# A change to a kernel

A Trainium2 kernel in raw Bass. Each change is traced through the code before it is run; then its result is given, and at the end why.

## The inputs

From the reference program:

~~~python
D_MODEL = 1024
BATCH = 1
SEQ = 256
DEPTH = 2
GRID_W = 64
CTX_LEN = 256
N_MIXERS = 4
BLOCK = 128
WINDOW = 128
WIN_HEADS = 16
WIN_KV = 4
WIN_HD = 64
AX_HEADS = 8
AX_KV = 2
AX_HD = 128
ML_HEADS = 4
ML_DK = 128
ML_DV = 256
ML_CHUNK = 128
D_FF = 2816
ROPE_THETA = 10000.0
EPS = 1e-6
NEG = -1e30
DEPTH_2 = 1
HEAD_DIM = 64
N_NSA_HEADS = 8
N_NSA_KV = 2
NSA_GROUP = N_NSA_HEADS // N_NSA_KV
N_FOX_HEADS = 8
D_NSA = N_NSA_HEADS * HEAD_DIM
D_FOX = N_FOX_HEADS * HEAD_DIM
D_MIX = D_NSA + D_FOX
D_KV = N_NSA_KV * HEAD_DIM
D_PROJ = D_NSA + 6 * D_KV + 3 * N_NSA_HEADS + 3 * D_FOX + N_FOX_HEADS
CMP_BLOCK = 32
CMP_STRIDE = 16
CMP_HIDDEN = 128
SEL_BLOCK = 64
SEL_TOPK = 16
WINDOW_2 = 512
Q_BLOCK = 128
N_EXPERTS = 32
TOP_K = 4
D_FF_2 = D_MODEL
SWIGLU_LIMIT = 7.0
SWIGLU_ALPHA = 1.702
PLE_DIM = 256
NEG_2 = -1e30
FORCED_SCORE = 1e9
_drawn_inputs = setup_inputs
def setup_inputs(seed=0):
    out = dict(first_inputs(seed))
    for name, value in second_inputs(seed + 1).items():
        if name != "x":
            out[name + "_2"] = value
    return out
def setup_inputs(seed=0):
    import zlib
    import numpy as np
    out = dict(_drawn_inputs(seed))
    spreads = {}
    factors = {'win_q_norm': 4.206,
     'win_k_norm': 3.993,
     'win_sink': 8.0,
     'pe_cmp_k_2': 3.532,
     'b_router_2': 3.022,
     'b_up_2': 8.0,
     'b_down_2': 8.0,
     'ln_ple_2': 150.082,
     'ln_f_2': 22.85}
    for name, (base, spread) in spreads.items():
        noise = np.random.default_rng([zlib.crc32(name.encode()), seed]).standard_normal(out[name].shape)
        drawn = base * np.exp(spread * noise) if base else spread * noise
        out[name] = jnp.asarray(drawn.astype(out[name].dtype))
    for name, factor in factors.items():
        out[name] = (out[name] * factor).astype(out[name].dtype)
    return out
~~~

## The kernel

This version passes the check below. Parts that the changes do not touch are left out, as marked.

~~~python
from contextlib import ExitStack
import numpy as np
import concourse.bass as bass
from concourse import mybir
F32 = mybir.dt.float32
F32R = mybir.dt.float32r
I32 = mybir.dt.int32
ALU = mybir.AluOpType
ACT = mybir.ActivationFunctionType
AX_X = mybir.AxisListType.X
P = 128
D = 1024
KC = D // P
T = 256
TT = 2 * T
# ... lines 16 to 18 left out
FF = 2816
FC = FF // P
# ... lines 21 to 37 left out
CELL = 2048
CELLS = 6
# ... lines 40 to 74 left out
NORM_GROUPS = {1: 9, 2: 10, 3: 11}
# ... lines 76 to 79 left out
def plan_weights():
# ... lines 81 to 87 left out
    plan["moe"] = dict(first=[None] * CELLS)
    for name, base, items in RUNS:
        if name in ("moe", "gate"):
            at = 0
        at += at % 2 if name == "ada" else 0
        for k in range(base, base + items):
            c = at % CELLS
            loads[c] += name != "moe"
            plan[name]["first"][k] = dict(cell=c, landed=16 * loads[c], before=last[c])
            last[c] = (name, k)
# ... lines 98 to 103 stand in the diff
ROUTE_INV = 4
ROUTE_EXP = 9
ROUTE_CHOSEN = 13
H_HALVES = dict(win_out=0, down0=8, sc_out=16, down1=24, w_out=32)
H_UPDATES = dict(win_out=8, down0=16, sc_out=24, down1=32, w_out=40, moe=48, ple=56)
NORMS = [dict(T=T, shift=True, ready=None), dict(T=T, shift=True, ready=H_UPDATES["win_out"]),
         dict(T=T, shift=True, ready=H_UPDATES["down0"]), dict(T=T, shift=True, ready=H_UPDATES["sc_out"]),
         dict(T=T, shift=False, ready=H_UPDATES["down1"], gain="ln1"),
         dict(T=T, shift=False, ready=None, gain="gn", groups=2),
         dict(T=T, shift=False, ready=H_UPDATES["moe"], gain="ln_ple"),
         dict(T=T, shift=False, ready=H_UPDATES["ple"], gain="ln_f")]
_scaled = _split = 0
for _n, _x in enumerate(NORMS):
# ... lines 117 to 125 left out
def build(nc, wdense, wmoe, small_d, tab_d, tab2_d, x_d, ctx_d, p_d, wg_d, wr_d, bup_d, bdown_d, out_d):
    with ExitStack() as stack:
        def sb(name, shape, dt=F32):
            return stack.enter_context(nc.sbuf_tensor(name, shape, dt))
        def sem(name):
            return stack.enter_context(nc.semaphore(name))
# ... lines 132 to 136 left out
        A = sb("A", [P, 11264])
        A_at = nc.sbuf_base - 11264 * 4
        W = sb("W", [P, 3072])
        sq = sb("sq", [P, 2, TT])
        rstd = sb("rstd", [P, TT])
# ... lines 142 to 147 left out
        eps = sb("eps", [P, 1])
# ... lines 149 to 152 left out
        ps = stack.enter_context(nc.psum_tensor("ps", [P, 8, 512], F32))
# ... lines 154 to 177 left out
        aL_both = placed("aL_both", ring_at + 4 * (CELLS + 4) * CELL, 2 * KC * T)[:].rearrange("p (i c t) -> p i c t", i=2, c=KC)
        aL_hi, aL_lo = aL_both[:, 0], aL_both[:, 1]
# ... lines 180 to 203 left out
        def wait(e, s, value):
            if not isinstance(value, int) or value > 0:
                e.wait_ge(s, value)
# ... lines 207 to 220 left out
        rq, nrq, nsink, q_rt = rstd[:, 0:32], rstd[:, 32:64], rstd[:, 64:80], rstd[:, 96:128]
        ff = A[:, 0:FC * TT].rearrange("p (c t) -> p c t", c=FC)
        qk_proj, qk_sq, qk_ss, q_root = sem("qk_proj"), sem("qk_sq"), sem("qk_ss"), sem("q_root")
# ... lines 224 to 230 stand in the diff
        att_s, att_l, att_nm = sem("att_s"), sem("att_l"), sem("att_nm")
# ... lines 232 to 248 stand in the diff
            return W[:, (kind * 2 + b) * T:(kind * 2 + b + 1) * T]
        def used(name, k):
# ... lines 251 to 254 left out
            if name in ("win_out", "sc_in", "sc_out"):
                return dict(win_out=wo_out, sc_in=sc_proj, sc_out=sc_out)[name], 2 * k + 2
            if name in ("up0", "up1"):
                return ffn_at(int(name[-1]), "up", 2 * k + 2)
            if name in ("down0", "down1"):
                return ffn_at(int(name[-1]), *(("fed", k + 1) if k < 9 else ("right" if k == 9 else "down", KC)))
# ... lines 261 to 317 left out
        root_taken, norm_wide = sem("root_taken"), sem("norm_wide")
        x_gained, x_sq, x_acc = (sem(n) for n in ("x_gained", "x_sq", "x_acc"))
        x_acc_at = sq[:, 0, 0:T]
        ADDED_CHUNKS = {1: KC - 1, 2: 5, 3: KC - 1, 4: 5}
# ... lines 322 to 464 left out
        def _(sp):
# ... lines 466 to 497 left out
            for name, base, items in RUNS[:RUNS.index(("w_in", 0, 11))]:
                run(name, base, items)
                if (name, base) == ("qkv", 2):
                    sp.dma_start(hT[:, :, T:TT], ctx_d).then_inc(ctx_in, 16)
# ... lines 502 to 504 left out
            sp.wait_ge(*ffn_at(1, "down", KC))
# ... lines 506 to 517 left out
            sp.dma_start(hT[:, :, T:TT], wdense[PLAN["w_ple"]["source"]].rearrange("p (k n) -> p k n", k=KC)).then_inc(p_in, 16)
            def pair_fed(m):
                return 2 * (m + 1)
            def expert_weights():
# ... lines 522 to 529 left out
                for p in range(1, TURNING):
# ... lines 531 to 533 left out
                    for m in range(MPAIRS):
# ... lines 535 to 537 left out
                        if s >= 0:
                            sp.wait_ge(moe["fed"], 2 * (s + (s >= APART) + 1))
                        load_pair(m, e, pair_slot(main, p, m))
                with sp.Fori(TURNING, NE) as p:
                    e = sp.value_load(order[0:1, bass.ds(p, 1)], min_val=0, max_val=NE - 1)
                    for m in range(MPAIRS):
                        sp.wait_ge(moe["fed"], p * MCELLS + pair_fed(m) - MCELLS)
                        load_pair(m, e, m)
            def more_weights():
                def again(p, x):
                    e = sp.value_load(order[0:1, bass.ds(x, 1)], min_val=0, max_val=NE - 1)
                    for m in range(MPAIRS):
                        sp.wait_ge(moe["fed"], since(more, "fed") + p * MCELLS + pair_fed(m) - MCELLS)
                        load_pair(m, e, m)
                sp.wait_ge(split_lo, split_count("gate", 0))
                sp.wait_ge(split_hi, split_count("gate", 1))
                for k in range(2, 4):
                    sp.wait_ge(landed[k], PLAN["gate"]["first"][k]["landed"])
                passes(sp, more, again)
                sp.wait_ge(moe["fed"], since(more, "fed") + NE * LATER * MCELLS)
                for k in range(4):
                    sp.dma_start(ring[:, k * CELL:(k + 1) * CELL], wdense[PLAN["gate"]["source"] + k]).then_inc(landed[k], 16)
# ... lines 560 to 562 left out
            for n, (a, b) in enumerate(OUT_PARTS):
# ... lines 564 to 567 left out
        def _(pool):
            def dup_keys():
                for t in range(2):
                    pool.wait_ge(qk_rope, 24 + 3 * (t + 1))
                    pool.wait_ge(k_scaled, t + 1)
                    for g in range(2 * t, 2 * t + 2):
                        for half in range(2):
                            pool.tensor_copy(kd[64 * half:64 * half + 64, g * TT:(g + 1) * TT],
# ... lines 576 to 583 stand in the diff
                    pool.wait_ge(norm_sq, 8 * n + c + 1)
                    if c >= 2:
# ... lines 586 to 617 left out
        def _(act):
# ... lines 619 to 640 left out
            def norm(n, src=None, before=lambda: None, early={}):
# ... lines 642 to 655 left out
                act.activation(rstd[:, 0:width], ps[:, x["bank"], 0:width], ACT.Sqrt, bias=eps[:, 0:1]).then_inc(norm_root, 1)
                before()
                if x["split"]:
                    layer, which = n // 2, n % 2
                    for c in range(KC):
                        act.wait_ge(norm_scaled, x["scaled0"] + c + 1)
                        shift = dict(bias=mod[:, 48 * layer + 24 * which + c, 0:1]) if x["shift"] else {}
                        act.activation(aL_hi[:, c, :], aL[:, c, :], ACT.Identity if x["shift"] else ACT.Copy, **shift).then_inc(norm_hi, 1)
                        if c == 1 and n in NORM_GROUPS:
                            ada_copy(NORM_GROUPS[n])
            def window_qkv():
                def ctx_square(c):
                    if c >= 4:
                        act.wait_ge(ctx_sum, c - 3)
                    act.activation(sq4[:, c % 4, :], hT[:, c, T:TT], ACT.Square).then_inc(ctx_sq, 1)
                def ctx_rounds(*chunks):
                    for c in chunks:
                        act.wait_ge(ctx_scaled, c + 1)
                        act.activation(ctx_hi[:, c, :], ctx_f[:, c, :], ACT.Identity, bias=mod[:, c, 1:2]).then_inc(ctx_rounded, 1)
                def query(t):
# ... lines 676 to 679 left out
                    act.activation(qall[:, t, :], qk_bank(t)[:, 0:T], ACT.Copy, scale=qg[:]).then_inc(q_gained, 1)
# ... lines 681 to 683 left out
                def key_root(j):
                    act.wait_ge(qk_ss, 9 + j)
# ... lines 686 to 692 stand in the diff
                act.wait_ge(ctx_in, 16)
                for c in range(4):
# ... lines 695 to 713 left out
                act.activation(q_rt, ps[:, 2, 0:32], ACT.Sqrt, bias=eps[:, 0:1]).then_inc(q_root, 1)
# ... lines 715 to 721 left out
            def win_attention():
                def exps(c):
                    for b in range(2):
                        st = stats[:, 32 * (c % 2):32 * (c % 2) + 32]
                        act.wait_ge(att_nm, 2 * c + b + 1)
                        for s in range(2):
                            L = winL(c, b)[:, s, :]
# ... lines 729 to 731 left out
                        act.activation(st[:, 12 + 2 * b:14 + 2 * b], st[:, 4 + 2 * b:6 + 2 * b], ACT.Exp,
                                       bias=vec("sink", 2 * c + b, 2 * c + b + 1)).then_inc(att_e, 1)
# ... lines 734 to 743 left out
                def finish(c):
                    act.wait_ge(att_o, c + 1)
                    act.activation(aL_hi[:, c, :], ps[:, 6, 0:T], ACT.Copy).then_inc(norm_hi, 1)
# ... lines 747 to 758 left out
            def ffn(L):
                up, down = f"up{L}", f"down{L}"
                def rounded(j):
# ... lines 762 to 771 stand in the diff
                    if j == 0:
                        round_item(up, 2)
                    for s in range(1 if j == FC - 1 else 0, 2):
# ... lines 775 to 781 stand in the diff
                    if j >= FC - 2:
                        round_item(down, j + 2 - FC)
                    if j == FC - 2:
                        center(FC - 1, 0)
                    if j >= 1:
                        rounded(j - 1)
                rounded(FC - 1)
                for k in range(2, 11):
                    round_item(down, k)
            def short_conv():
                def mixed(n):
                    act.wait_ge(sc_mix, n + 1)
                    act.activation(sc_hi[:, n, :], A[:, n * T:(n + 1) * T], ACT.Copy).then_inc(norm_hi, 1)
                for n in range(KC):
                    b = n % 2
                    for k in sc_due(n):
# ... lines 798 to 810 stand in the diff
                for k in range(1, 3):
                    round_item("sc_out", k)
            def block2_in():
                for f in range(16):
# ... lines 815 to 827 left out
                    elif f < 12:
                        act.activation(q2[:, f % 4, f // 4 - 1, :], src, ACT.Copy, scale=QSCALE).then_inc(in_copied, 1)
# ... lines 830 to 837 left out
            def gates2():
                act.wait_ge(tm_proj, 5)
                act.wait_ge(gate_x, 1)
                act.activation(gates, gate_logits[:, :, 0:24], ACT.Exp, scale=-1.0).then_inc(gate_a, 1)
                act.activation(gtmp[:, 16:32], gtmp[:, 0:16], ACT.Abs).then_inc(gate_a, 1)
                act.wait_ge(gate_a, 2)
                act.activation(gtmp[:, 32:48], gtmp[:, 16:32], ACT.Exp, scale=-1.0).then_inc(gate_a, 1)
# ... lines 845 to 847 left out
                act.activation(gtmp[:, 48:64], gtmp[:, 32:48], ACT.Ln, bias=1.0).then_inc(gate_a, 1)
# ... lines 849 to 859 left out
            def attention2():
# ... lines 861 to 873 left out
                def finish(n):
                    c, kind = kind_units[n]
                    if kind >= 2:
                        act.wait_ge(b_o, n + 1)
                        act.activation(aL[:, c + 4 * (kind - 2), :], ps[:, 4 + kind, 0:T], ACT.Square).then_inc(norm_sq, 1)
                        act.activation(oT2[:, c + 4 * (kind - 2), :], ps[:, 4 + kind, 0:T], ACT.Copy).then_inc(b_out, 1)
# ... lines 880 to 890 left out
                for n in range(2, 14):
# ... lines 892 to 900 left out
                    if n == 12:
                        act.wait_ge(norm_sum, 8 * 5 + 4)
                        act.activation(rstd[:, 0:2], ps[:, 0, 0:2], ACT.Sqrt, bias=eps[:, 0:1], scale=2.0).then_inc(root_taken, 1)
            def norm_out():
                act.wait_ge(norm_sum, 8 * 5 + 8)
                act.activation(rstd[:, 2:4], ps[:, 1, 0:2], ACT.Sqrt, bias=eps[:, 0:1], scale=2.0).then_inc(norm_root, 1)
# ... lines 907 to 909 left out
            def route():
# ... lines 911 to 924 left out
                for i in range(4):
                    act.wait_ge(x_turned, i + 1)
                    act.activation(xt_pairs[:, i // 2, i % 2], ps[:, 2 + i, :].rearrange("p (c i r) -> p c i r", c=4, r=2), ACT.Copy,
                                   scale=tok_inv[:, i // 2:i // 2 + 1]).then_inc(x_ready, 1)
# ... lines 929 to 1021 left out
            def ple():
# ... lines 1023 to 1052 left out
                act.activation(last_rt, ps[:, 4, T:T + 2], ACT.Sqrt, bias=eps[:, 0:1]).then_inc(norm_root, 1)
# ... lines 1054 to 1056 left out
            def gained(c):
                act.activation(aL[:, c, :], hT[:, c, 0:T], ACT.Copy, scale=vec("ln_f", c, c + 1)).then_inc(x_gained, 1)
# ... lines 1059 to 1081 left out
        def _(dve):
            def constants():
                dve.memset(conds, 0.0).then_inc(conds_ready, 1)
                dve.memset(eps[:], EPS).then_inc(mod_ready, 1)
                dve.wait_ge(consts_in, 32)
                dve.tensor_scalar(qg[:], vec("q_gain"), QSCALE, None, ALU.mult).then_inc(mod_ready, 1)
            def modulation(g):
                dve.wait_ge(ada_turned, g + 1)
                dve.tensor_reduce(ada_sums.rearrange("p (b m) -> p b m", b=4),
                                  ps[:, ADA_BANK[g], :].rearrange("p (b t m) -> p b m t", b=4, t=4)[:, :, 0:4], AX_X, ALU.add).then_inc(mod_ready, 1)
# ... lines 1092 to 1116 left out
            def invert(n):
                cols = slice(0, 2 if n else T)
                dve.wait_ge(norm_root, n + 1)
                dve.reciprocal(rstd[:, cols], rstd[:, cols]).then_inc(norm_inv, 1)
            def norm(n, src=None, first=None):
# ... lines 1122 to 1124 left out
                def scale(c):
                    gain = ag[:, n, c, 0:1] if n < 4 else vec(x["gain"], c, c + 1)
                    factor = rstd[:, 0:T] if n == 0 else ps[:, SPREAD_BANK[n] + c * G // KC, 0:T]
                    dve.scalar_tensor_tensor(out=aL[:, c, :], in0=src[:, c, 0:T], scalar=gain, in1=factor,
                                             op0=ALU.mult, op1=ALU.mult).then_inc(norm_scaled, 1)
                def split(c):
                    parts = out_both if n == 5 else aL_both
                    hi, lo = parts[:, 0, c, :].bitcast(F32), parts[:, 1, c, :]
                    dve.wait_ge(norm_hi, x["split0"] + c + 1)
                    if x["shift"]:
                        dve.scalar_tensor_tensor(out=lo, in0=aL[:, c, :], scalar=mod[:, 48 * (n // 2) + 24 * (n % 2) + c, 0:1], in1=hi,
                                                 op0=ALU.add, op1=ALU.subtract).then_inc(norm_lo, 1)
# ... lines 1137 to 1143 stand in the diff
                if n == 0:
                    dve.wait_ge(norm_inv, 1)
                else:
                    dve.wait_ge(norm_wide, n)
                for c in range(KC + 1):
                    if n == 5 and c == 4:
                        dve.wait_ge(norm_wide, n + 1)
                    if c < KC:
                        scale(c)
                    if c == 0 and first:
                        split_item(*first)
                    if n == 5 and c == 1:
                        dve.wait_ge(norm_root, n + 1)
                        dve.reciprocal(rstd[:, 2:4], rstd[:, 2:4]).then_inc(norm_inv, 1)
                    if c >= 1 and x["split"]:
                        split(c - 1)
            def window_qkv():
# ... lines 1161 to 1188 left out
                rope(1)
                rope(2)
# ... lines 1191 to 1197 stand in the diff
                ctx_scale(0, 1, 2)
                split_item("qkv", QKV_ORDER[4])
# ... lines 1200 to 1218 left out
            def win_attention():
# ... lines 1220 to 1237 left out
                def sums(c):
# ... lines 1239 to 1244 left out
                    for b in range(2):
                        for s in range(2):
                            L = winL(c, b)[:, s, :]
                            dve.tensor_scalar(L, L, st[:, 20 + 2 * b + s:21 + 2 * b + s], None, ALU.mult).then_inc(att_p, 1)
                def rest(c):
                    dve.wait_ge(norm_hi, NORMS[0]["split1"] + c + 1)
                    dve.tensor_tensor(aL_lo[:, c, :], ps[:, 6, 0:T], aL_hi[:, c, :].bitcast(F32), ALU.subtract).then_inc(norm_lo, 1)
# ... lines 1252 to 1277 left out
            def down_residual(L, gate):
                for n in range(KC):
                    dve.wait_ge(*ffn_at(L, "right", n + 1))
                    residual_half(n, 1, gate, h_half)
                for n in range(KC):
                    dve.wait_ge(*ffn_at(L, "down", n + 1))
                    dve.wait_ge(h_half, H_HALVES["down0" if L == 0 else "down1"] + n + 1)
                    residual_half(n, 0, gate, h_updated)
            def first_two(n, name):
# ... lines 1287 to 1290 left out
                modulation(NORM_GROUPS[n])
            def ffn(L, after):
                up, down = f"up{L}", f"down{L}"
# ... lines 1294 to 1314 stand in the diff
                        split_item(down, j + 2 - FC)
                    if j >= 1:
                        rest(j - 1)
                rest(FC - 1)
                for k in range(2, 11):
                    split_item(down, k)
                dve.wait_ge(mod_ready, modulated(NORM_GROUPS[2 * L + 1]))
                down_residual(L, 48 * L + 40)
                split_half(after, 0, 0)
# ... lines 1324 to 1329 stand in the diff
                for n in range(KC):
                    b = n % 2
# ... lines 1332 to 1344 stand in the diff
                    dve.wait_ge(sc_shift, 2 * n + 1)
                    dve.scalar_tensor_tensor(out=o[:, 0:T - 1], in0=cu[:, 1:T], scalar=w(2), in1=o[:, 0:T - 1],
# ... lines 1347 to 1355 stand in the diff
                for k in range(2):
                    split_item("sc_out", k)
                dve.wait_ge(mod_ready, modulated(NORM_GROUPS[2]))
                residual(sc_out, 48 + 16, {2: ("sc_out", 2), 4: ("sc_out", 3), KC: ("up1", 0)}, H_HALVES["sc_out"])
            def block2_in():
                dve.tensor_reduce(add_tiles, ident.rearrange("p (t m) -> p m t", t=4), AX_X, ALU.add).then_inc(cmp_tiles, 1)
# ... lines 1362 to 1380 left out
            def attention2():
# ... lines 1382 to 1408 left out
                def decays():
                    dve.wait_ge(cmp_turned, 3)
                    for h in range(2):
                        rows = slice(64 * h, 64 * h + 4)
                        dve.tensor_copy(decay[rows, :], ps[rows, 6, T:TT]).then_inc(gate_x, 1)
# ... lines 1414 to 1432 left out
                def cmp_sums():
                    den, safe, inv, scale = (cmp_st[:, k, :] for k in (1, 2, 3, 4))
# ... lines 1435 to 1448 left out
                    dve.tensor_tensor(flat, flat, scale.unsqueeze(2).broadcast_to([P, 16, 16]), ALU.mult).then_inc(c_p, 1)
# ... lines 1450 to 1454 left out
                def scores(n):
                    c, kind = kind_units[n]
# ... lines 1457 to 1461 left out
                    for h in range(2):
                        dve.memset(st[:, 30 + h:31 + h], 0.0)
                        for s in range(2):
                            nk = (s + 1) * P
                            bias = table2("causal", s * T, s * T + nk) if kind == 3 else slopes[:, 2 * c + h, T - nk:T]
# ... lines 1467 to 1469 left out
                def sums(n):
                    c, kind = kind_units[n]
# ... lines 1472 to 1475 left out
                    scale = st[:, 12:16]
                    if kind < 3:
                        scale = st[:, 16:20]
                        gate = gates.rearrange("p s (c h k) -> p c k h s", c=4, h=2)[:, c, kind]
                        bstep(dve.tensor_tensor(scale.rearrange("p (h s) -> p h s", h=2), st[:, 12:16].rearrange("p (h s) -> p h s", h=2), gate, ALU.mult))
                        bown()
                    for h in range(2):
                        for s in range(2):
                            Lu = L2(n, h, s, 0, (s + 1) * P)
                            dve.tensor_scalar(Lu, Lu, scale[:, 2 * h + s:2 * h + s + 1], None, ALU.mult).then_inc(b_p, 1)
# ... lines 1486 to 1504 left out
            def plain_residual(signal, halves):
                for n in range(KC):
                    h = hT[:, n, 0:T]
                    dve.wait_ge(signal, n + 1)
                    dve.tensor_tensor(h, ps[:, n, T:TT], h, ALU.add).then_inc(h_half, 1)
                    dve.wait_ge(h_half, halves + n + 1)
                    dve.tensor_tensor(h, ps[:, n, 0:T], h, ALU.add).then_inc(h_updated, 1)
            def route():
# ... lines 1513 to 1516 left out
                def own():
                    dve.wait_ge(route_x, n[0])
# ... lines 1519 to 1525 stand in the diff
                dve.wait_ge(route_proj, 1)
                for s in range(2):
# ... lines 1528 to 1620 left out
            def experts(M, n_route=None):
# ... lines 1622 to 1637 left out
                def extra_glu(p, j):
                    g, l, bank = m_gl2[:, :, 0, :], m_gl2[:, :, 1, :], (4, 6)[j]
# ... lines 1640 to 1791 left out
        def _(pe):
# ... lines 1793 to 1798 left out
            def split_tile(out, name, k, half, a_hi, a_lo, signal=None):
                n, b, cols = split_count(name, k), split_buf(name, k), slice(half * P, half * P + P)
                pe.wait_ge(split_hi, n)
                for c in range(KC):
                    pe.matmul(out, wd_hi[:, b, c, cols], a_hi[:, c, :], start=(c == 0), stop=False)
                    pe.matmul(out, wd_hi[:, b, c, cols], a_lo[:, c, :], start=False, stop=False)
                pe.wait_ge(split_lo, n)
                for c in range(KC):
                    mm = pe.matmul(out, wd_lo[:, b, c, cols], a_hi[:, c, :], start=False, stop=(c == KC - 1))
                if signal is not None:
                    mm.then_inc(signal, 1)
            def halves(n):
                return ps[:, n, :].rearrange("p (i t) -> p i t", i=2)
            def wide_tile(bank, name, k, half, parts, signal):
                n, b, cols = split_count(name, k), split_buf(name, k), slice(half * P, half * P + P)
                pe.wait_ge(split_hi, n)
                for c in range(KC):
                    pe.matmul(halves(bank), wd_hi[:, b, c, cols], parts[:, :, c, :], start=(c == 0), stop=False)
                pe.wait_ge(split_lo, n)
                for c in range(KC):
                    mm = pe.matmul(ps[:, bank, T:TT], wd_lo[:, b, c, cols], parts[:, 0, c, :], start=False, stop=(c == KC - 1))
                mm.then_inc(signal, 1)
            def first_tiles(outs, name, items, signal, turn=None, wide=False):
                x = NORMS[dict(qkv=0, up0=1, sc_in=2, up1=3, w_in=4, w_out=5, gate=6)[name]]
                a = out_both if name == "w_out" else aL_both
                tiles = [(outs[2 * i + half], k, split_buf(name, k), slice(half * P, half * P + P))
                         for i, k in enumerate(items) for half in range(2)]
                for c in range(KC):
                    pe.wait_ge(norm_lo, x["split0"] + c + 1)
                    for out, k, b, cols in tiles:
                        if c == 0:
                            pe.wait_ge(split_hi, split_count(name, k))
                        if wide:
                            pe.matmul(halves(out), wd_hi[:, b, c, cols], a[:, :, c, :], start=(c == 0), stop=False)
                        else:
                            pe.matmul(out, wd_hi[:, b, c, cols], a[:, 0, c, :], start=(c == 0), stop=False)
                            pe.matmul(out, wd_hi[:, b, c, cols], a[:, 1, c, :], start=False, stop=False)
                    if c == 2 and turn is not None:
                        ada_turn(turn)
                for out, k, b, cols in tiles:
                    pe.wait_ge(split_lo, split_count(name, k))
                    for c in range(KC):
                        mm = pe.matmul(ps[:, out, T:TT] if wide else out, wd_lo[:, b, c, cols], a[:, 0, c, :], start=False, stop=(c == KC - 1))
                    mm.then_inc(signal, 1)
# ... lines 1843 to 1887 left out
            def first_sums():
                for c in range(KC):
                    pe.wait_ge(norm_sq, c + 1)
                    pe.matmul(ps[:, NORMS[0]["bank"], 0:T], table("mean"), sq4[:, c % 4, :], start=(c == 0), stop=(c == KC - 1)).then_inc(norm_sum, 1)
# ... lines 1892 to 1901 left out
            def norm(n):
                bank, last = NORMS[n]["bank"], ADDED_CHUNKS[n]
                def sums():
                    for c in range(last, KC - 1):
                        pe.wait_ge(norm_sq, 8 * n + c + 1)
                        token_sums(bank, aL[:, c, :], c == last, False).then_inc(norm_sum, 1)
                    pe.wait_ge(x_acc, added(n + 1))
                    token_sums(bank, sq4[:, 3, :], last == KC - 1, False).then_inc(norm_sum, last)
                    pe.wait_ge(norm_sq, 8 * n + KC)
                    token_sums(bank, aL[:, KC - 1, :], False, True).then_inc(norm_sum, 1)
# ... lines 1912 to 1924 left out
            def window_qkv():
# ... lines 1926 to 1945 left out
                def ctx_sums(*chunks):
                    for c in chunks:
                        pe.wait_ge(ctx_sq, c + 1)
                        pe.matmul(ps[:, 6, 0:T], table("mean"), sq4[:, c % 4, :], start=(c == 0), stop=(c == KC - 1)).then_inc(ctx_sum, 1)
                def key_half(j, s):
                    bank = qk_bank(8 + j)[:, s * T:(s + 1) * T]
# ... lines 1952 to 1986 left out
                pe.wait_ge(q_gained, 8)
                key_half(1, 0)
# ... lines 1989 to 1995 stand in the diff
                rotate(8)
                pe.wait_ge(mod_ready, modulated(max(QKV_GROUPS.values())))
# ... lines 1998 to 2000 left out
            def win_attention():
                def scores(c):
                    g = c // 2
                    for b in range(2):
                        half = slice(64 * b, 64 * b + 64)
# ... lines 2006 to 2051 left out
            def project(name, parts, split0, signal, after):
# ... lines 2053 to 2060 left out
                for half in range(2):
                    for c in range(KC):
                        mm = pe.matmul(ps[:, half, T:TT], wd_lo[:, b, c, half * P:half * P + P], parts[:, 0, c, :], start=False,
                                       stop=(c == KC - 1))
                    mm.then_inc(signal, 1)
                for n in range(2, KC):
                    wide_tile(n, name, n // 2, n % 2, parts, signal)
# ... lines 2068 to 2080 stand in the diff
                    hi, lo = (w[:, b].rearrange("p k n -> p (k n)").rearrange("p (k n) -> p k n", k=2) for w in (wd_hi, wd_lo))
                    pe.wait_ge(split_hi, split_count(down, j))
                    if j < 10:
                        for group in ((2, 3, 6, 7), (4, 5, 0, 1)) if j == 0 else (range(KC),):
                            for k in range(2):
                                kk = 2 * j + k
# ... lines 2087 to 2093 stand in the diff
                            for k in range(2):
                                mm = pe.matmul(ps[:, n, T:TT], lo[:, k, n * P:(n + 1) * P], ff_hi[:, 2 * j + k], start=False,
                                               stop=(j == 9 and k == 1))
                            if j == 9:
                                mm.then_inc(ffn_sem["right"], 1)
                        if j < 9:
                            mm.then_inc(ffn_sem["fed"], 1)
                    else:
                        pe.wait_ge(*ffn_at(L, "act_lo", FC))
                        pe.wait_ge(split_lo, split_count(down, j))
                        for n in range(KC):
                            pe.wait_ge(h_half, H_HALVES[down] + n + 1)
                            for k in range(2):
                                kk, cols = 2 * j + k, slice(n * P, (n + 1) * P)
                                pe.matmul(ps[:, n, 0:T], hi[:, k, cols], ff_hi[:, kk], start=False, stop=False, skip_group_check=True)
                                pe.matmul(ps[:, n, 0:T], hi[:, k, cols], ff_lo[:, kk], start=False, stop=False, skip_group_check=True)
                                mm = pe.matmul(ps[:, n, 0:T], lo[:, k, cols], ff_hi[:, kk], start=False, stop=(k == 1), skip_group_check=True)
# ... lines 2111 to 2122 stand in the diff
            def block2_in():
                copied = [4, 8, 12, 16] + list(range(17, 29))
                pe.wait_ge(gw_in, 32)
                first_tiles([ps[:, t, 0:T] for t in range(4)], "w_in", (0, 1), in_proj)
                f = 4
                for item in range(2, 11):
                    if item in (2, 9, 10):
                        bank = {2: 4, 9: 5, 10: 6}[item]
                        split_tokens([ps[:, bank, s * T:(s + 1) * T] for s in range(2)], "w_in", item, aL_hi, aL_lo, tm_proj)
# ... lines 2132 to 2179 left out
            def attention2():
                def scores(n):
                    c, kind = kind_units[n]
# ... lines 2183 to 2216 left out
                def outputs(n):
                    c, kind = kind_units[n]
                    bank = 7 if kind == 3 else 6
# ... lines 2220 to 2322 left out
            def experts(M):
# ... lines 2324 to 2389 left out
                def up(j, p, more_to_come=False):
# ... lines 2391 to 2405 left out
                def down(kh, p, more_to_come=False):
# ... lines 2407 to 2596 left out
    return np.stack(tiles, axis=2).reshape(D, -1)
# ... lines 2598 to 2635 left out
def lay_out(i):
# ... lines 2637 to 2679 left out
    up = i["w_up_2"][0].reshape(NE, 2, 4, P, 2, 4, 256).transpose(0, 5, 1, 3, 2, 4, 6).reshape(NE, 8, P, CELL)
    down = i["w_down_2"][0].reshape(NE, 2, 4, P, 2, 512).transpose(0, 1, 4, 3, 2, 5).reshape(NE, 4, P, CELL)
# ... lines 2682 to 2703 left out
~~~

## The check

Each version is built for the chip and then run in the instruction-level simulator with its race detector on. The run must end, and the outputs must be finite and agree with the reference within bounds. A version can fail by a data race, a semaphore race, a deadlock, NaN or inf, wrong values, a read of memory that it has not written, or a refusal by the build. The simulator fills memory that was never written with NaN and refuses most reads of bytes that still belong to an earlier tile.

## Change 1, to the kernel above

~~~diff
--- before.py
+++ after.py
@@ -98,6 +98,7 @@
             at += 1
         at %= CELLS
     return plan, source
+SC_SUMS = 3 * KC
 SPLIT_STAGES = ("qkv", "win_out", "up0", "down0", "sc_in", "sc_out", "up1", "down1", "w_in", "w_out", "gate")
 PLAN, DENSE_ITEMS = plan_weights()
 SPLIT_ITEMS = [(name, k) for name in SPLIT_STAGES for k in (QKV_ORDER if name == "qkv" else range(PLAN[name]["items"]))]
@@ -224,7 +225,7 @@
         q_inv, q_gained, qk_rot, qk_rope = sem("q_inv"), sem("q_gained"), sem("qk_rot"), sem("qk_rope")
         k_root, k_inv, k_scaled = sem("k_root"), sem("k_inv"), sem("k_scaled")
         qk_bank = lambda t: ps[:, (0, 1, 5, 3, 0, 1, 5, 0, 5, 0)[t], :]
-        ctx_in, ctx_sq, ctx_sum, ctx_root = sem("ctx_in"), sem("ctx_sq"), sem("ctx_sum"), sem("ctx_root")
+        ctx_in, ctx_sq, ctx_sum = sem("ctx_in"), sem("ctx_sq"), sem("ctx_sum")
         ctx_inv, ctx_scaled, ctx_rounded, ctx_split = sem("ctx_inv"), sem("ctx_scaled"), sem("ctx_rounded"), sem("ctx_split")
         sq4 = sq[:].rearrange("p b (h t) -> p (b h) t", h=2)
         v_proj, v_ready, kd_ready = sem("v_proj"), sem("v_ready"), sem("kd_ready")
@@ -232,17 +233,25 @@
         att_e, att_inv, att_p, att_t = sem("att_e"), sem("att_inv"), sem("att_p"), sem("att_t")
         att_pt, att_o = sem("att_pt"), sem("att_o")
         wo_out = sem("wo_out")
-        FFN_COUNTS = dict(up=2 * FC, center=2 * FC, shift=4 * FC, silu=FC, act=FC, act_hi=FC, act_lo=FC, fed=9, right=KC, down=KC)
+        FFN_COUNTS = dict(up=2 * FC, center=2 * FC, shift=2 * FC, shift_value=4 * FC, silu=FC, act=FC, act_hi=FC, act_lo=FC, fed=9, right=KC, down=KC)
         ffn_sem = {k: sem("ffn_" + k) for k in FFN_COUNTS}
         def ffn_at(L, name, value):
             return ffn_sem[name], FFN_COUNTS[name] * L + value
-        sc_proj, sc_c, sc_cu, sc_center = sem("sc_proj"), sem("sc_c"), sem("sc_cu"), sem("sc_center")
+        sc_proj, summed, sc_cu, sc_center = sem("sc_proj"), sem("summed"), sem("sc_cu"), sem("sc_center")
         sc_shift, sc_mix, sc_out = sem("sc_shift"), sem("sc_mix"), sem("sc_out")
+        def up_summed(L, value):
+            return summed, (2 * FC + SC_SUMS) * L + value
+        def sc_summed(value):
+            return summed, 2 * FC + value
         def ffn_buf(kind, b):
             o = (kind * 2 + b) * T
             return W[:, o:o + T]
         def ffn_bank(j, s):
-            return ps[:, 2 * (j % 3) + s, 0:T]
+            return 2 * (j % 3) + s
+        def ffn_up(s):
+            return ffn_buf(3, s)
+        TAPS = ((0, slice(1, T), slice(0, T - 1)), (2, slice(0, T - 1), slice(1, T)))
+        tap_of_value = rstd[:, T:TT]
         def conv(L, tap, s):
             return vec("conv", (L * 3 + tap) * 2 * FC + s * FC, (L * 3 + tap) * 2 * FC + (s + 1) * FC)
         def sc_buf(kind, b):
@@ -576,8 +585,14 @@
                                              kn[64 * (g % 2):64 * (g % 2) + 64, t, :]).then_inc(kd_ready, 1)
             def ffn(L):
                 for j in range(FC):
+                    pool.wait_ge(*ffn_at(L, "center", j * 2 + 2))
+                    value = ffn_buf(1, j % 2)
+                    for i, (tap, to, of) in enumerate(TAPS):
+                        pool.tensor_scalar(tap_of_value[:, to], ffn_up(1)[:, of], conv(L, tap, 1)[:, j:j + 1], None, ALU.mult).then_inc(ffn_sem["shift_value"], 1)
+                        pool.wait_ge(*ffn_at(L, "shift_value", 4 * j + 2 * i + 1))
+                        pool.tensor_tensor(value[:, to], value[:, to], tap_of_value[:, to], ALU.add).then_inc(ffn_sem["shift_value"], 1)
+                        pool.wait_ge(*ffn_at(L, "shift_value", 4 * j + 2 * i + 2))
                     pool.wait_ge(*ffn_at(L, "silu", j + 1))
-                    pool.wait_ge(*ffn_at(L, "shift", j * 4 + 4))
                     pool.tensor_tensor(ff[:, j, T:TT], ffn_buf(2, j % 2), ffn_buf(1, j % 2), ALU.mult).then_inc(ffn_sem["act"], 1)
             def norm_squares(n):
                 for c in range(1, ADDED_CHUNKS[n]):
@@ -686,7 +701,7 @@
                     act.activation(rt[:, j, :], ps[:, (3, 1)[j], :], ACT.Sqrt, bias=eps[:, 0:1]).then_inc(k_root, 1)
                 def ctx_root_():
                     act.wait_ge(ctx_sum, 8)
-                    act.activation(rstd[:, T:TT], ps[:, 6, 0:T], ACT.Sqrt, bias=eps[:, 0:1]).then_inc(ctx_root, 1)
+                    act.activation(rstd[:, T:TT], ps[:, 6, 0:T], ACT.Sqrt, bias=eps[:, 0:1]).then_inc(root_taken, 1)
                 query(0)
                 query(1)
                 round_item("qkv", QKV_ORDER[2])
@@ -762,10 +777,10 @@
                     act.wait_ge(*ffn_at(L, "act", j + 1))
                     act.activation(ff_hi[:, j], ff[:, j, T:TT], ACT.Copy).then_inc(ffn_sem["act_hi"], 1)
                 def center(j, s):
-                    act.wait_ge(*ffn_at(L, "up", j * 2 + s + 1))
+                    act.wait_ge(*up_summed(L, j * 2 + s + 1))
                     if j >= 2:
                         act.wait_ge(*ffn_at(L, "act", j - 1))
-                    act.activation(ffn_buf(s, j % 2), ffn_bank(j, s), ACT.Copy, scale=conv(L, 1, s)[:, j:j + 1]).then_inc(ffn_sem["center"], 1)
+                    act.activation(ffn_buf(s, j % 2), ffn_up(s), ACT.Copy, scale=conv(L, 1, s)[:, j:j + 1]).then_inc(ffn_sem["center"], 1)
                 bring_in(ACT.Silu, L)
                 for j in range(FC):
                     b = j % 2
@@ -775,7 +790,7 @@
                         center(j, s)
                     if j == 0:
                         round_item(up, 3)
-                    act.wait_ge(*ffn_at(L, "shift", j * 4 + 2))
+                    act.wait_ge(*ffn_at(L, "shift", j * 2 + 2))
                     act.activation(ffn_buf(2, b), ffn_buf(0, b), ACT.Silu).then_inc(ffn_sem["silu"], 1)
                     if 1 < j < FC - 2:
                         round_item(up, j + 2)
@@ -798,13 +813,11 @@
                         round_item("sc_in", k)
                     if n >= 1:
                         mixed(n - 1)
-                    act.wait_ge(sc_proj, 3 * n + 1)
-                    if n >= 2:
-                        act.wait_ge(sc_mix, n - 1)
-                    act.activation(sc_buf(0, b), ps[:, 3 * b, 0:T], ACT.Copy).then_inc(sc_c, 1)
                     if n in SC_BETWEEN:
                         round_item("sc_in", SC_BETWEEN[n])
                     act.wait_ge(sc_cu, n + 1)
+                    if n >= 2:
+                        act.wait_ge(sc_mix, n - 1)
                     act.activation(sc_buf(2, b), sc_buf(1, b), ACT.Copy, scale=vec("sc_conv", 8 + n, 9 + n)).then_inc(sc_center, 1)
                 round_item("sc_out", 0)
                 mixed(KC - 1)
@@ -1137,7 +1150,7 @@
                     else:
                         dve.tensor_tensor(lo, aL[:, c, :], hi, ALU.subtract).then_inc(norm_lo, 1)
                 if n == 5:
-                    dve.wait_ge(root_taken, 1)
+                    dve.wait_ge(root_taken, 2)
                     dve.reciprocal(rstd[:, 0:2], rstd[:, 0:2]).then_inc(norm_inv, 1)
                 elif n > 0:
                     invert(n)
@@ -1191,7 +1204,7 @@
                 modulation(QKV_GROUPS[3])
                 split_item("qkv", QKV_ORDER[3])
                 rope(3)
-                dve.wait_ge(ctx_root, 1)
+                dve.wait_ge(root_taken, 1)
                 dve.reciprocal(rstd[:, T:TT], rstd[:, T:TT]).then_inc(ctx_inv, 1)
                 rope(4)
                 dve.wait_ge(ctx_inv, 1)
@@ -1294,21 +1307,25 @@
                 def rest(j):
                     dve.wait_ge(*ffn_at(L, "act_hi", j + 1))
                     dve.tensor_tensor(ff_lo[:, j], ff[:, j, T:TT], ff_hi[:, j].bitcast(F32), ALU.subtract).then_inc(ffn_sem["act_lo"], 1)
-                def shifts(j):
+                def sums_and_shifts(j):
                     for s in range(2):
-                        y, c = ffn_bank(j, s), ffn_buf(s, j % 2)
-                        dve.wait_ge(*ffn_at(L, "center", j * 2 + s + 1))
-                        dve.scalar_tensor_tensor(out=c[:, 1:T], in0=y[:, 0:T - 1], scalar=conv(L, 0, s)[:, j:j + 1], in1=c[:, 1:T],
+                        dve.wait_ge(*ffn_at(L, "up", j * 2 + s + 1))
+                        if j >= 1:
+                            dve.wait_ge(*(ffn_at(L, "shift_value", 4 * j) if s else ffn_at(L, "shift", 2 * j)))
+                        dve.tensor_reduce(ffn_up(s), ps[:, ffn_bank(j, s), :].rearrange("p (i t) -> p t i", i=2), AX_X, ALU.add).then_inc(summed, 1)
+                    dve.wait_ge(*ffn_at(L, "center", j * 2 + 1))
+                    gate = ffn_buf(0, j % 2)
+                    for i, (tap, to, of) in enumerate(TAPS):
+                        dve.scalar_tensor_tensor(out=gate[:, to], in0=ffn_up(0)[:, of], scalar=conv(L, tap, 0)[:, j:j + 1], in1=gate[:, to],
                                                  op0=ALU.mult, op1=ALU.add).then_inc(ffn_sem["shift"], 1)
-                        dve.wait_ge(*ffn_at(L, "shift", j * 4 + 2 * s + 1))
-                        dve.scalar_tensor_tensor(out=c[:, 0:T - 1], in0=y[:, 1:T], scalar=conv(L, 2, s)[:, j:j + 1], in1=c[:, 0:T - 1],
-                                                 op0=ALU.mult, op1=ALU.add).then_inc(ffn_sem["shift"], 1)
+                        if i == 0:
+                            dve.wait_ge(*ffn_at(L, "shift", j * 2 + 1))
                 split_item(up, 2)
                 for j in range(FC):
                     if j < FC - 1:
-                        shifts(j)
+                        sums_and_shifts(j)
                     if j == FC - 2:
-                        shifts(FC - 1)
+                        sums_and_shifts(FC - 1)
                     if 0 < j < FC - 2:
                         split_item(up, j + 2)
                     if j >= FC - 2:
@@ -1324,6 +1341,8 @@
                 if L == 0:
                     split_half(after, 0, 1)
             def short_conv():
+                def both_halves(out, bank):
+                    dve.tensor_reduce(out, ps[:, bank, :].rearrange("p (i t) -> p t i", i=2), AX_X, ALU.add).then_inc(summed, 1)
                 def rest(n):
                     dve.wait_ge(norm_hi, NORMS[2]["split1"] + n + 1)
                     dve.tensor_tensor(sc_lo[:, n, :], A[:, n * T:(n + 1) * T], sc_hi[:, n, :].bitcast(F32), ALU.subtract).then_inc(norm_lo, 1)
@@ -1332,13 +1351,16 @@
                     for k in sc_due(n):
                         split_item("sc_in", k)
                     w = lambda tap: vec("sc_conv", 8 * tap + n, 8 * tap + n + 1)
-                    dve.wait_ge(sc_c, n + 1)
+                    cu, o = sc_buf(1, b), sc_buf(2, b)
+                    dve.wait_ge(sc_proj, 3 * n + 1)
+                    both_halves(sc_buf(0, b), 3 * b)
                     dve.wait_ge(sc_proj, 3 * n + 2)
                     if n >= 2:
                         dve.wait_ge(sc_center, n - 1)
                         dve.wait_ge(sc_shift, 2 * (n - 1))
-                    cu, o = sc_buf(1, b), sc_buf(2, b)
-                    dve.tensor_tensor(cu, ps[:, 3 * b + 1, 0:T], sc_buf(0, b), ALU.mult).then_inc(sc_cu, 1)
+                    both_halves(cu, 3 * b + 1)
+                    dve.wait_ge(*sc_summed(3 * n + 2))
+                    dve.tensor_tensor(cu, cu, sc_buf(0, b), ALU.mult).then_inc(sc_cu, 1)
                     dve.wait_ge(sc_center, n + 1)
                     dve.scalar_tensor_tensor(out=o[:, 1:T], in0=cu[:, 0:T - 1], scalar=w(0), in1=o[:, 1:T],
                                              op0=ALU.mult, op1=ALU.add).then_inc(sc_shift, 1)
@@ -1347,9 +1369,11 @@
                                              op0=ALU.mult, op1=ALU.add).then_inc(sc_shift, 1)
                     if n in SC_BETWEEN:
                         split_item("sc_in", SC_BETWEEN[n])
+                    dve.wait_ge(sc_proj, 3 * n + 3)
+                    both_halves(sc_buf(3, b), 3 * b + 2)
                     dve.wait_ge(sc_shift, 2 * n + 2)
-                    dve.wait_ge(sc_proj, 3 * n + 3)
-                    dve.tensor_tensor(A[:, n * T:(n + 1) * T], ps[:, 3 * b + 2, 0:T], o, ALU.mult).then_inc(sc_mix, 1)
+                    dve.wait_ge(*sc_summed(3 * n + 3))
+                    dve.tensor_tensor(A[:, n * T:(n + 1) * T], sc_buf(3, b), o, ALU.mult).then_inc(sc_mix, 1)
                     if n >= 1:
                         rest(n - 1)
                 rest(KC - 1)
@@ -1519,7 +1543,7 @@
                 step(dve.memset(lgx[:, :, NE:NE + 8], -3e38))
                 step(dve.memset(pos[:, :, PASSES:PASSES + 1], -1.0))
                 step(dve.tensor_copy(expert_of, table("slot", 0, NE)))
-                dve.wait_ge(root_taken, 2)
+                dve.wait_ge(root_taken, 3)
                 step(dve.reciprocal(tok_inv, tok_rt))
                 assert n[0] == ROUTE_INV
                 own()
@@ -1989,7 +2013,7 @@
                 key_half(0, 1)
                 key_half(1, 1)
                 key_sums(0)
-                pe.wait_ge(ctx_root, 1)
+                pe.wait_ge(root_taken, 1)
                 values(0)
                 key_sums(1)
                 values(1)
@@ -2068,13 +2092,13 @@
                 norm(after)
             def ffn(L):
                 up, down = f"up{L}", f"down{L}"
-                first_tiles([ps[:, t, 0:T] for t in range(4)], up, (0, 1), ffn_sem["up"], NORM_GROUPS[2 * L + 1])
+                first_tiles(range(4), up, (0, 1), ffn_sem["up"], NORM_GROUPS[2 * L + 1], wide=True)
                 for j in range(2, FC):
                     if j >= 3:
-                        pe.wait_ge(*ffn_at(L, "shift", 4 * (j - 2)))
+                        pe.wait_ge(*up_summed(L, 2 * (j - 2)))
                     for s in range(2):
-                        split_tile(ffn_bank(j, s), up, j, s, aL_hi, aL_lo, ffn_sem["up"])
-                pe.wait_ge(*ffn_at(L, "shift", 4 * (FC - 2)))
+                        wide_tile(ffn_bank(j, s), up, j, s, aL_both, ffn_sem["up"])
+                pe.wait_ge(*up_summed(L, 2 * (FC - 2)))
                 pe.wait_ge(mod_ready, modulated(NORM_GROUPS[2 * L + 1]))
                 for j in range(11):
                     b = split_buf(down, j)
@@ -2087,7 +2111,7 @@
                                 pe.wait_ge(*ffn_at(L, "act_lo", kk + 1))
                                 for n in group:
                                     if kk == 0 and n in (4, 0):
-                                        pe.wait_ge(*ffn_at(L, "shift", 4 * (FC - 1 if n else FC)))
+                                        pe.wait_ge(*up_summed(L, 2 * (FC - 1 if n else FC)))
                                     pe.matmul(halves(n), hi[:, k, n * P:(n + 1) * P], ff_both[:, :, kk], start=(kk == 0), stop=False)
                         pe.wait_ge(split_lo, split_count(down, j))
                         for n in range(KC):
@@ -2111,12 +2135,12 @@
                             mm.then_inc(ffn_sem["down"], 1)
                 norm(2 * L + 2)
             def short_conv():
-                first_tiles([ps[:, t, 0:T] for t in range(4)], "sc_in", (0, 1), sc_proj, NORM_GROUPS[2])
+                first_tiles(range(4), "sc_in", (0, 1), sc_proj, NORM_GROUPS[2], wide=True)
                 for n in range(4, 24):
                     m, kind = n // 3, n % 3
                     if m >= 2 and kind == 0:
-                        pe.wait_ge(sc_mix, m - 1)
-                    split_tile(ps[:, 3 * (m % 2) + kind, 0:T], "sc_in", n // 2, n % 2, aL_hi, aL_lo, sc_proj)
+                        pe.wait_ge(*sc_summed(3 * (m - 1)))
+                    wide_tile(3 * (m % 2) + kind, "sc_in", n // 2, n % 2, aL_both, sc_proj)
                 pe.wait_ge(sc_mix, KC - 1)
                 pe.wait_ge(mod_ready, modulated(NORM_GROUPS[2]))
                 project("sc_out", sc_both, NORMS[2]["split1"], sc_out, 3)
~~~

### Trace

1. Hunks in order.
 - `SC_SUMS = 3 * KC` = 24 is new.
 - `ctx_root` goes and its increment moves onto `root_taken`. The later waits become 2 and 3, and the DVE and PE context waits become `root_taken` 1.
 - `shift` drops to 2*FC per layer and `shift_value` (4*FC) is new. `sc_c` goes and `summed` is new.
 - `ffn_bank` now returns an integer. `ffn_up(s)` is W columns 1536+256s. `tap_of_value` is `rstd[:, T:TT]`.
 - Pool takes over the value-side taps.
 - ACT centres from `ffn_up`. ACT loses the `sc_c` copy and keeps the `sc_mix` wait.
 - DVE reduces both bank halves in ffn and in short_conv.
 - PE uses wide tiles, and its bank-release waits move to `summed`.

2. Semaphore counts. Two names are added and two removed, so the total number is unchanged. `summed` gets 2 per j over FC=22, which is 44 for layer 0. The short convolution adds 3 per n over 8, which is 24, and layer 1 starts at 68. `up_summed(1, v)` = 68+v and `sc_summed(v)` = 44+v, so both match. DVE alone increments `summed`.

3. Does `root_taken` still mean the right event? The printed ACT increments are the context root (1) and the n==12 root in attention2 (2), then the route root. DVE waits 1 in window_qkv, 2 in norm 5 and 3 in route. The route increment lies in lines left out; the old wait for 2 there implies exactly one. All are on ACT in program order, so the shift by one is consistent.

4. What do the wide tiles compute? `halves(bank)` receives hi·[hi, lo] as two 256-column halves, 512 fp32 in all, which is exactly one bank. The first matmul has start and covers the whole bank. lo·hi is then added into `T:TT`. `"p (i t) -> p t i"` reduced over X yields half0+half1, which is all three products. The DVE input is one PSUM tensor and the output is fp32 SBUF, so it is legal. `first_tiles(range(4), ...)` passes integers, and `halves(out)` and `ps[:, out, T:TT]` take integers.

5. Could `T:TT` of banks 0..5 hold something live? The modulation read spans an ADA bank, its `T:TT` half included, in the first 4 of every 32 columns. The down phase waits `mod_ready` before its first write, which suggests the ADA bank is not among 0..5; the `ADA_BANK` and `SPREAD_BANK` tables are left out. The Trainium skill's PSUM page says start clears the written bits of the whole bank and that engines collide by bank and quadrant. The old half-bank tiles would therefore already have been exposed to most sharing of this kind.

6. PSUM release in ffn. Tile j uses banks 2(j%3) and +1.
 - For j=3, PE waits `up_summed` 2, the sums of j=0. For j=10 it waits 16, through j=7. For j=21 it waits 38, through j=18. Each is the tile three earlier.
 - Before down, 2*20=40 covers j=19 (banks 2,3), so group 2,3,6,7 is free.
 - n=4 waits 42 (j=20, banks 4,5) and n=0 waits 44 (j=21, banks 0,1). ACT no longer reads these banks in ffn.

7. `ffn_up` has only one copy per s. Can DVE overwrite it under a reader?
 - s=0, trip j, waits `shift` 2j, so both gate taps of j-1 are complete. Those taps waited for center 2(j-1)+1, so ACT's read is complete too. The tail keeps the center order: center(21,0) comes at ACT j=20, after center(20,1).
 - s=1 waits `shift_value` 4j, which means all four Pool steps of j-1. Pool began them after center 2j, ACT's read of value j-1. Both copies are held.
 - Trip 0 has no wait. In layer 1 its previous users belong to short_conv, and the sc_out residual and norm chain precede the up tiles.

8. Pool steps on trip j. `tensor_scalar` writes `tap_of_value` and increments to 4j+1; Pool waits for it, adds in place to 4j+2 and waits, then repeats for tap 2 to 4j+3 and 4j+4.
 - Every read after write has its completion wait, as do the rewrite of `tap_of_value` and the final multiply.
 - Tap 0 takes 0:T-1 into 1:T and tap 2 takes 1:T into 0:T-1, as the old code did. No cell is read before its write: slice 1:256 is written and read, then 0:255.
 - All operands are SBUF fp32, so no PSUM operand reaches Pool.
 - The removed `shift` 4j+4 wait covered value taps (now waited on Pool) and gate taps. ACT's silu waits `shift` 2j+2 and Pool waits silu, so the gate side holds too.

9. Is `rstd[:, T:TT]` free in ffn? Its printed user is the context root, inverted on DVE and consumed in window_qkv, long before. `invert(n)` with n>0 takes columns 0:2, norm 5 also inverts 2:4, and `rq`, `nrq`, `nsink` and `q_rt` lie below column 128. No printed line reads 256:512 during ffn.

10. Value buffer `ffn_buf(1, j%2)`. ACT center j≥2 waits act j-1, so Pool's product of j-2 is complete. Silu's output buffer gets the same cover. DVE now touches only the gate buffer; its second tap waits `shift` 2j+1.

11. Can the new ring DVE → ACT → Pool → DVE stall?
 - DVE sum(j,1) needs Pool taps j-1. They need center(j-1,1), hence sum(j-1,1), plus Pool's product j-2, hence silu(j-2) and gate taps j-2. All are earlier.
 - At the tail DVE issues trips 20 and 21 back to back. Trip 21 s=1 waits `shift_value` 84, Pool trip 20. That needs center 42, issued by ACT at j=20 before round(down,0), and silu(19). The gate tap of 21 waits center 43, which ACT issues in its j=20 trip once `up_summed` reaches 43; DVE increments that before its s=1 wait.
 - Center(21,0) also needs act 20, Pool trip 19, whose silu is older. Then center(21,1) waits summed 44. No cycle appears. The inner waits of `round_item` are left out; its calls keep their place relative to the centres.

12. Short convolution. n=0 sums banks 0, 1, 2 to give 45, 46, 47. The product waits 46, so both `sc_buf(0)` and `cu` are complete, and its in-place output is elementwise. The mix waits 47 plus `sc_shift` 2.
 - For n≥2 the sum into `cu` is preceded by `sc_center` n-1 and `sc_shift` 2(n-1), closing both readers.
 - `sc_buf(0,b)` was read by product n-2, and `sc_center` n-1 had been waited on inside trip n-2, after ACT's wait on `sc_cu`. `sc_buf(3,b)` was read by mix n-2; rest(n-2) in trip n-1 waits `norm_hi`, which follows `sc_mix`.
 - ACT writes `o` after `sc_mix` n-1.

13. Bank release here: m=2 waits `sc_summed(3)`, all of m=0. m=7 waits 18, through m=5, the same banks 3..5. Before project, `sc_mix` 7 covers m=6's banks 0..2. Banks 3..5 come after the chunk loop, which needs the split of mix 7; that loop's waits are in lines left out. DVE trip n now waits straight on `sc_proj` 3n+1, and ACT's rounding no longer waits on it, so ACT only runs earlier.

14. Weighing. No fault follows from the printed lines. The riskiest new access is DVE's reuse of the single `ffn_up(1)` under Pool, closed by `ffn_at(L, "shift_value", 4 * j)`. What remains is unseen users of W 1536:2048, of `rstd[:, T:TT]`, or of `root_taken`. The forecast is a pass.

Verdict before the run: it passes the check (chance of passing: 82 in 100).

### Result

The version passed the check. It also gave the right result on a Trainium2 chip.

## Why change 1 passed

A near version failed with a data race:

~~~text
RaceCondition: Single-core race (core 0)
WRITE(W) without proper synchronization with prior op READ(W) which is DVE instruction #326, but this WRITE is only synchronized with DVE instructions through #325.
Prior Instruction I-4421 : DVE TensorScalarPtr wait:S[ffn_shift]>=1 out=[dt.float32@W_set:[[3072, 128], [1, 255]]] in=[dt.float32@W_set+1537:[[3072, 128], [1, 255]], dt.float32@small_set+232:[[754, 128], [1, 1]], dt.float32@W_set:[[3072, 128], [1, 255]]] op0=AluOpType.mult reverse0=False op1=AluOpType.add reverse1=False apply_transpose=False is_tensor_scalar_addr=False is_scalar_tensor_tensor=True is_tensor_tensor_scan=False negate_second_output=False  update:S[ffn_shift]++1
[cut]
~~~

From that version to this one:

~~~diff
--- before.py
+++ after.py
@@ -1311,6 +1311,6 @@
                     for s in range(2):
                         dve.wait_ge(*ffn_at(L, "up", j * 2 + s + 1))
-                        if s == 1 and j >= 1:
-                            dve.wait_ge(*ffn_at(L, "shift_value", 4 * j))
+                        if j >= 1:
+                            dve.wait_ge(*(ffn_at(L, "shift_value", 4 * j) if s else ffn_at(L, "shift", 2 * j)))
                         dve.tensor_reduce(ffn_up(s), ps[:, ffn_bank(j, s), :].rearrange("p (i t) -> p t i", i=2), AX_X, ALU.add).then_inc(summed, 1)
                     dve.wait_ge(*ffn_at(L, "center", j * 2 + 1))
~~~

The change gives each side one sum buffer, `ffn_up(s)` = `ffn_buf(3, s)`, which every trip rewrites. The riskiest spot is the gate side: `dve.tensor_reduce(ffn_up(0), ...)` of trip j overwrites W from column 1536 while the second gate tap of trip j-1 may still be reading it.

`ffn_at(L, "shift", 2 * j)` orders them, since each trip adds two to `ffn_sem["shift"]`. For s = 1 the last readers are Pool's taps, which start after ACT's centre read and are held by `shift_value` 4j.

The near version kept only the second wait. Its message names I-4421, a DVE read at `W_set+1537` with 255 columns that waits for `S[ffn_shift]>=1`: the second gate tap of trip 0 in layer 0. DVE did not wait for its `ffn_shift` update to 2 before the overwrite (ACT waits for it only before its Silu), so the write was synchronized only through #325, likely the first tap. The unnamed writer is likely trip 1's reduce into `ffn_up(0)`.

The deciding rule comes from the message: program order on DVE does not count as completion of an earlier read. The Trainium skill's Vector engine page measures same-engine read-after-write as unsafe without a semaphore, but gives no measurement for this write-after-read. The near version on a chip is not run. The shown version also gave the right result on a chip.

The trace in hindsight. The forecast was right. Step 7 decided it: it asked whether DVE can overwrite the single `ffn_up` copy under a reader and closed s = 0 with `shift` 2j, the very wait that the near version lacked, and s = 1 with `shift_value` 4j. Step 14 ranked `ffn_up(1)` as riskiest; the near run shows the gate copy needs its wait as well. 

Steps 3, 5, 9, 11 and 13 leaned on left-out lines: the route increment of `root_taken`, the `ADA_BANK` table, unseen users of `rstd[:, T:TT]`, the inner waits of `round_item`, and the waits of the chunk loop in `project`. The pass settles that none of these made the checker fail.

To carry over. When a PSUM source is replaced by a single SBUF buffer rewritten each trip, check that the writer waits for the completion count of the last read of the previous trip, for each buffer separately and also where reader and writer are both on DVE.
